# A change to a kernel

A Trainium2 kernel in Tile. Each change is traced through the code before it is run; then its result is given, and at the end why.

## The inputs

From the reference program:

~~~python
D_MODEL = 1024
BATCH = 1
SEQ = 256
DEPTH = 1
HEAD_DIM = 64
Q_BLOCK = 128
A_HEADS = 4
IDX_HEADS = 4
IDX_DIM = 32
DSA_TOPK = 256
B_HEADS = 4
N_NSA_KV = 6
CMP_BLOCK = 32
CMP_STRIDE = 16
CMP_HIDDEN = 256
SLC_BLOCK = 64
SLC_TOPN = 16
WINDOW = 512
FORCE_SCORE = 1e9
C_HEADS = 4
C_VDIM = 2 * HEAD_DIM
N_BUCKETS = 32
MAX_DISTANCE = 128
N_BIAS_HEADS = A_HEADS + B_HEADS + C_HEADS
N_EXPERTS = 32
TOP_K = 4
D_FF = D_MODEL
SWIGLU_LIMIT = 7.0
SWIGLU_ALPHA = 1.702
DN_ALPHA = (2 * DEPTH) ** 0.25
DN_BETA = (8 * DEPTH) ** -0.25
LN_EPS = 1e-5
A_W = A_HEADS * HEAD_DIM
B_W = B_HEADS * HEAD_DIM
C_W = C_HEADS * C_VDIM
IN_SIZES = (A_HEADS * HEAD_DIM, HEAD_DIM, HEAD_DIM,
            IDX_HEADS * IDX_DIM, IDX_DIM, IDX_HEADS,
            B_HEADS * HEAD_DIM, N_NSA_KV * HEAD_DIM, 3 * B_HEADS,
            C_HEADS * 2 * HEAD_DIM, C_HEADS * 2 * HEAD_DIM, C_W,
            3 * D_MODEL)
D_IN = sum(IN_SIZES)
kernel_name = "hybrid_dsa_nsa_diff_moe_deepnorm_adaln"
def setup_inputs(seed: int = 0) -> dict:
    key = jax.random.key(seed)
    ks = jax.random.split(key, 32)
    L, D = DEPTH, D_MODEL
    cmp_in = CMP_BLOCK * HEAD_DIM
    return {
        "x": _normal(ks[0], (BATCH, SEQ, D), 1.0),
        "c": _normal(ks[1], (BATCH, D), 1.0),
        "rel_bias": _normal(ks[2], (N_BUCKETS, N_BIAS_HEADS), 0.5),
        "mod_attn_w": _normal(ks[3], (L, D, 3 * D), 0.1 * D ** -0.5),
        "mod_attn_b": _normal(ks[4], (L, 3 * D), 0.02),
        "w_in": _normal(ks[5], (L, D, D_IN), D ** -0.5),
        "cmp_pos": _normal(ks[6], (L, 2, CMP_BLOCK, HEAD_DIM), 0.1),
        "cmp_w1": _normal(ks[7], (L, 2, cmp_in, CMP_HIDDEN), cmp_in ** -0.5),
        "cmp_w2": _normal(ks[8], (L, 2, CMP_HIDDEN, HEAD_DIM), CMP_HIDDEN ** -0.5),
        "diff_lambda": _normal(ks[9], (L, 4, HEAD_DIM), 0.1),
        "diff_norm_g": 1.0 + _normal(ks[10], (L, C_VDIM), 0.02),
        "w_branch_a": _normal(ks[11], (L, A_W, D), A_W ** -0.5),
        "w_branch_b": _normal(ks[12], (L, B_W, D), B_W ** -0.5),
        "w_branch_c": _normal(ks[13], (L, C_W, D), C_W ** -0.5),
        "w_out": _normal(ks[14], (L, D, D), DN_BETA * D ** -0.5),
        "ln1_g": 1.0 + _normal(ks[15], (L, D), 0.02),
        "ln1_b": _normal(ks[16], (L, D), 0.02),
        "mod_ffn_w": _normal(ks[17], (L, D, 3 * D), 0.1 * D ** -0.5),
        "mod_ffn_b": _normal(ks[18], (L, 3 * D), 0.02),
        "router_w": _normal(ks[19], (L, D, N_EXPERTS), D ** -0.5),
        "router_b": _normal(ks[20], (L, N_EXPERTS), 0.01),
        "exp_w_gu": _normal(ks[21], (L, N_EXPERTS, D, 2 * D_FF), D ** -0.5),
        "exp_b_gu": _normal(ks[22], (L, N_EXPERTS, 2 * D_FF), 0.02),
        "exp_w_down": _normal(ks[23], (L, N_EXPERTS, D_FF, D), DN_BETA * D_FF ** -0.5),
        "exp_b_down": _normal(ks[24], (L, N_EXPERTS, D), 0.02),
        "ln2_g": 1.0 + _normal(ks[25], (L, D), 0.02),
        "ln2_b": _normal(ks[26], (L, D), 0.02),
    }
def setup_inputs(seed=0):
    import zlib
    import numpy as np
    out = dict(_drawn_inputs(seed))
    spreads = {}
    factors = {'cmp_pos': 3.288,
     'diff_lambda': 5.356,
     'diff_norm_g': 6.158,
     'router_b': 4.155,
     'exp_b_gu': 8.0,
     'exp_b_down': 6.38,
     'ln2_g': 2.801,
     'ln2_b': 2.803}
    for name, (base, spread) in spreads.items():
        noise = np.random.default_rng([zlib.crc32(name.encode()), seed]).standard_normal(out[name].shape)
        drawn = base * np.exp(spread * noise) if base else spread * noise
        out[name] = __import__('jax').numpy.asarray(drawn.astype(out[name].dtype))
    for name, factor in factors.items():
        out[name] = (out[name] * factor).astype(out[name].dtype)
    return out
~~~

## The kernel

This version passes the check below. Parts that the changes do not touch are left out, as marked.

~~~python
import math
from contextlib import ExitStack
import numpy as np
import concourse.bass as bass
import concourse.tile as tile
from concourse import mybir
F32 = mybir.dt.float32
F32R = mybir.dt.float32r
I32 = mybir.dt.int32
AF = mybir.ActivationFunctionType
OP = mybir.AluOpType
AX = mybir.AxisListType
S = 256
D = 1024
NE = 32
LAM_INIT = 0.2
ALPHA = 2.0 ** 0.25
# ... lines 18 to 23 left out
RAW_BUFS = 5
AHEAD = 4
CONSTS = {}
def _constants():
# ... lines 28 to 46 left out
    at, arrays = 0, []
    for name, a in parts:
# ... lines 49 to 51 left out
        arrays.append(a)
# ... lines 53 to 64 left out
class Stream:
    def __init__(self, nc, pool, ahead):
        self.nc, self.pool, self.ahead = nc, pool, ahead
        self.todo, self.highs, self.lows, self.parts, self.at = [], 0, 0, {}, {}
        self.extra = None
    def raw(self, ap, n=2048):
        r = self.pool.tile([128, 2048], F32, tag="raw", name="raw", bufs=RAW_BUFS)
        self.nc.sync.dma_start(out=r[:, :n], in_=ap)
        return r
    def tile(self, tag, half=None):
        if self.extra is not None and half % 7 < 3:
            return self.extra.tile([128, 1024], F32R, tag=tag + "2", name=tag, bufs=3)
        return self.pool.tile([128, 1024], F32R, tag=tag, name=tag, bufs=4)
    def add(self, key, get, n=2048):
        self.at[key] = len(self.todo)
        self.todo.append((key, get, n))
    def high(self, last):
        while self.highs <= min(last, 2 * len(self.todo) - 1):
# ... lines 83 to 85 left out
            if s == 0:
                self.cur = self.raw(get(), n)
# ... lines 88 to 93 left out
    def low(self, last):
        while self.lows <= min(last, self.highs - 1):
            part = self.parts[self.lows]
            src, hi, _, m = part
# ... lines 98 to 104 left out
    def use(self, key, s):
# ... lines 106 to 108 left out
        _, hi, lo, m = self.parts.pop(h)
        return lambda a, w: (hi[:, a:a + w], lo[:, a:a + w])
def body(tc, A, taps=None):
    nc = tc.nc
    ctx = ExitStack()
    V, ACT, PE, POOL = nc.vector, nc.scalar, nc.tensor, nc.gpsimd
    with ctx:
        wp = ctx.enter_context(tc.tile_pool(name="w", bufs=1))
        cp = ctx.enter_context(tc.tile_pool(name="const", bufs=1))
        psp = ctx.enter_context(tc.tile_pool(name="ps", bufs=8, space=bass.MemoryType.PSUM))
        dp = ctx.enter_context(tc.tile_pool(name="dram", bufs=1, space=bass.MemoryType.DRAM))
        ctx.enter_context(tc.manual_schedule(engines={mybir.EngineType.PE, mybir.EngineType.SP, mybir.EngineType.Pool}))
        W = Stream(nc, wp, 3)
# ... lines 122 to 133 left out
        cst = cp.tile([128, A["cst"].shape[1]], F32, name="cst")
        def C(name, rows=128):
            at, n = CONSTS[name]
            return cst[:rows, at:at + n]
        eps = cp.tile([128, 1], F32, name="eps")
        V.memset(eps, EPS)
# ... lines 140 to 142 left out
        def s8(shape, name, dt=F32):
            return cp.tile(shape, dt, tag="s8", name=name, bufs=6)
        g2d = dp.tile([1, D], F32, name="g2d")
        p1 = ExitStack()
        with p1:
            q = p1.enter_context(tc.tile_pool(name="p1", bufs=1))
            def s4(name, shape=(128, D)):
                return q.tile(list(shape), F32, tag="s4", name=name, bufs=8)
            def s2(name, shape=(128, 512), dt=F32):
                return q.tile(list(shape), dt, tag="s2", name=name, bufs=11)
            def s1(name, shape):
                return q.tile(list(shape), F32, tag="s1", name=name, bufs=7)
            def s15(name, shape=(128, 384)):
                return q.tile(list(shape), F32, tag="s15", name=name, bufs=9)
# ... lines 157 to 159 left out
            POOL.dma_start(out=mb, in_=A["moda_b"])
            crow = s4("crow")
            nc.sync.dma_start(out=crow, in_=A["crow"].partition_broadcast(128))
            xT = s8([128, 8, S], "xT")
            moda = {0: W.raw(A["moda"][0])}
            nc.sync.dma_start(out=xT[:, 0:2], in_=A["xT"][:, 0:2])
            wg1 = {0: W.raw(A["wg1"][0], 1504)}
            srow = s4("srow")
            ACT.activation(srow, crow, AF.Tanh, scale=0.5)
# ... lines 169 to 177 left out
            POOL.memset(tab, 1.0)
            def small_loads():
                nc.sync.dma_start(out=ccol, in_=A["ccol"])
                nc.sync.dma_start(out=cst, in_=A["cst"])
                nc.sync.dma_start(out=tab[0:32], in_=A["rel"])
                nc.sync.dma_start(out=onehot, in_=A["onehot"])
                nc.sync.dma_start(out=pos, in_=A["cpos"])
                for dup in range(2):
                    nc.sync.dma_start(out=w2[:, :, :, dup], in_=A["cw2"])
                nc.sync.dma_start(out=dl, in_=A["dlam"].partition_broadcast(128))
                nc.sync.dma_start(out=gC, in_=A["dnorm"].partition_broadcast(128))
                nc.sync.dma_start(out=rw, in_=A["rw"])
                nc.sync.dma_start(out=rb, in_=A["rb"].partition_broadcast(128))
# ... lines 191 to 193 left out
            hh = s8([128, 8, S], "hh", F32R)
            hl = s8([128, 8, S], "hl", F32R)
            g1 = [ps() for _ in range(7)]
            g1w = {}
            def g1_prepare(k):
                r = moda.pop(k) if k in moda else W.raw(A["moda"][k])
                w = wg1.pop(k) if k in wg1 else W.raw(A["wg1"][k], 1504)
                if k in (2, 4, 6):
                    nc.sync.dma_start(out=xT[:, k:k + 2], in_=A["xT"][:, k:k + 2])
# ... lines 203 to 205 left out
                for s in (1, 0):
                    V.tensor_tensor_reduce(out=junk, in0=r[:, s * D:(s + 1) * D], in1=srow, scale=0.5,
# ... lines 208 to 211 left out
                ACT.activation(ht, xT[:, k], AF.Identity, scale=sc1[:, k:k + 1], bias=mod[:, k:k + 1])
                ACT.activation(hh[:, k], ht, AF.Copy)
                V.tensor_sub(hl[:, k], ht, hh[:, k].bitcast(F32))
                for half, pieces in enumerate((
# ... lines 216 to 220 left out
                )):
                    hi, lo = W.tile("hi"), W.tile("lo")
# ... lines 223 to 231 left out
            def g1_multiply(k):
                for half in range(2):
                    hi, lo = g1w.pop((k, half))
                    for n in range(7):
                        blk = 7 * half + n
                        o = g1[blk // 2][:, (blk % 2) * 256:(blk % 2) * 256 + 256]
                        c = slice(n * 128, (n + 1) * 128)
# ... lines 239 to 244 left out
            ACT.activation(scol, ccol, AF.Tanh, scale=0.5)
            V.scalar_tensor_tensor(scol, scol, 1.0, ccol, op0=OP.add, op1=OP.mult)
            V.tensor_scalar(scol, scol, 0.5, None, op0=OP.mult)
            W.add("u0", lambda: A["wu0"], 1664)
            for u in range(4):
                W.add(("c", u), lambda u=u: A["wck"][u] if u < 2 else A["wcv"][u - 2])
                W.add(("cmp", u), lambda u=u: A["cw1"][u // 2, u % 2])
            for u in range(12):
                W.add(("mg", u), lambda u=u: A["wmg"][u])
            for name, u in (("br", 0), ("br", 1), ("out", 0), ("br", 2), ("out", 1), ("br", 3), ("out", 2), ("out", 3)):
                W.add((name, u), lambda name=name, u=u: A["w" + name][u])
            W.ensure(2)
            qT = s8([128, 8, S], "qT")
# ... lines 258 to 265 left out
            ACT.activation(qT[:, 0], g1[0][:, 256:512], AF.Copy, scale=0.125)
# ... lines 267 to 272 left out
            POOL.dma_start(out=kv[64:128, 0, 0:255], in_=kvt[0:64, 0, 0:255])
            POOL.dma_start(out=kv[0:64, 1], in_=kvt[64:128, 1])
            ACT.activation(qT[:, 1:3], bank(1), AF.Copy, scale=0.125)
            V.tensor_copy(kT[:, 1:3], bank(6))
            ACT.activation(qT[:, 3:5], bank(2), AF.Copy, scale=0.125)
            ACT.activation(qT[:, 5:7], bank(3), AF.Copy, scale=0.125)
            vpad = s4("vpad", (128, 2, 448))
            POOL.memset(vpad, 0.0)
# ... lines 281 to 283 left out
            for s in range(2):
                w = W.use("u0", s)
                for i in range(2):
                    t = slice(i * 128, (i + 1) * 128)
# ... lines 288 to 296 left out
            POOL.dma_start(out=bd, in_=brow)
            POOL.dma_start(out=skew, in_=bd[:, None, :].to_broadcast([12, 128, 384]))
            src = skew[:]
            def bias_tile(f):
                t = s4("bias", (128, 4, 256))
                POOL.dma_start(out=t, in_=bass.AP(tensor=src.tensor, offset=src.offset + 127 + f * 4 * 128 * 384,
                                                  ap=[[383, 128], [128 * 384, 4], [1, 256]]))
                return t
            for i in range(2):
# ... lines 306 to 308 left out
                ACT.activation(bg[:, i], bb[i][:, 196:208].rearrange("p (h c) -> p h c", h=4), AF.Tanh, scale=0.5)
# ... lines 310 to 312 left out
            for h in range(4):
                b = ps()
                rows = slice(32 * h, 32 * h + 32)
                mm(b[:, 0:128], ix[rows, 0, 0:128], ix[rows, 1, 0:128], True, True, tile_position=(32 * h, 0))
                mm(b[:, 128:384], ix[rows, 0, 128:256], ix[rows, 1, :], True, True, tile_position=(32 * h, 0))
                t = s15("isc")
                ACT.activation(t, b[:, 0:384], AF.Relu, scale=32 ** -0.5)
                isc.append(t)
# ... lines 321 to 330 left out
            def take(rounds):
                for _ in range(rounds):
                    for i, wk in enumerate((work[:, 0:128], work[:, 128:384])):
                        V.max(out=m8[i], in_=wk)
                    for i, wk in enumerate((work[:, 0:128], work[:, 128:384])):
                        V.match_replace(out=wk, in_to_replace=m8[i], in_values=wk, imm_value=TAKEN)
            blks = []
            for j in range(2):
# ... lines 339 to 345 left out
                blks.append(bs)
            hb = ps()
            def compress(u):
                j, kh = divmod(u, 2)
                for s in range(2):
                    w = W.use(("cmp", u), s)
                    for k4 in range(4):
                        x = blks[j][:, 8 * kh + 4 * s + k4].rearrange("p r n -> p (r n)")
                        for n, part in enumerate(w(k4 * 256, 256)):
# ... lines 355 to 359 left out
            for u in range(2):
                for s in range(2):
                    w = W.use(("c", u), s)
# ... lines 363 to 373 left out
            for u in range(2):
                for s in range(2):
                    w = W.use(("c", 2 + u), s)
                    if u == 0:
                        ACT.activation(ckT[:, 2 * s:2 * s + 2], bk[s].rearrange("p (a t) -> p a t", a=2), AF.Copy)
                    for i in range(2):
                        t = slice(i * 128, (i + 1) * 128)
# ... lines 381 to 398 left out
            POOL.memset(hidv, 0.0)
            vc = s1("vc", (128, 2, 128))
            POOL.memset(vc, 0.0)
            Pc = s1("Pc", (128, 2, 4, 32))
            POOL.memset(Pc, 0.0)
# ... lines 404 to 408 left out
            def compressed_1():
# ... lines 410 to 413 left out
                ACT.activation(gt, gt, AF.Tanh, scale=math.sqrt(2.0 / math.pi))
# ... lines 415 to 430 left out
            def compressed_4():
                for e in range(2):
                    b = ps()
                    rows = slice(64 * e, 64 * e + 64)
                    for i in range(2):
                        for pr in range(2):
                            mm(b[:, i * 32 + pr * 16:i * 32 + pr * 16 + 15], qT[rows, 2 + pr, i * 128:(i + 1) * 128],
                               kc[rows, 0:15], True, True, tile_position=(64 * e, 0))
# ... lines 439 to 444 left out
                V.tensor_tensor(P3, P3, cm.rearrange("p i h -> p (i h)")[:, :, None].to_broadcast([128, 8, 15]),
                                OP.subtract)
                ACT.activation(P3, P3, AF.Exp)
            def compressed_5():
                V.tensor_reduce(cs, Pc[:, :, :, 0:15], axis=AX.X, op=OP.add)
                V.tensor_scalar(cs, cs, 1e-30, None, op0=OP.max)
                V.reciprocal(cs, cs)
# ... lines 452 to 459 left out
            tgx = s8([128, 4, 512], "tgx")
            gbank = {}
            def gate_half(u, s):
                w = W.use(("mg", u), s)
# ... lines 464 to 471 left out
            def gate_out(u):
                t = tgx[:, u] if u < 4 else s2("tg")
                ACT.activation(t, gbank.pop(u), AF.Tanh, scale=0.5)
                tg[u // 3, u % 3] = t
            R = {}
            def mod_row(r0, bias_row, done):
                state = {}
                def half(n):
                    if n == 0:
                        state["a"] = s4("acc")
                        POOL.memset(state["a"], 0.0)
                        POOL.dma_start(out=state["a"][0:1, :], in_=A["rows"][bias_row:bias_row + 1])
                    if n % 2 == 0:
                        state["r"] = W.raw(A["modg"][r0 + n // 2])
                    V.scalar_tensor_tensor(state["a"], state["r"][:, (n % 2) * D:(n % 2 + 1) * D], scol[:, n:n + 1],
                                           state["a"], op0=OP.mult, op1=OP.add)
                def total():
                    for n in range(2):
                        b = ps()
                        mm(b, C("ones"), state["a"][:, n * 512:(n + 1) * 512], True, True)
                        done(b, slice(n * 512, (n + 1) * 512))
                return [lambda n=n: half(n) for n in range(8)] + [total]
            def row(i):
                t = s4("row")
                POOL.dma_start(out=t, in_=A["rows"][i].partition_broadcast(128))
# ... lines 497 to 508 left out
            def gate2_done(b, c):
                if c.start == 0:
                    R["g2"] = s4("g2")
                V.tensor_scalar(R["g2"][:, c], b, 1.0, None, op0=OP.add)
                if c.start:
                    nc.sync.dma_start(out=g2d, in_=R["g2"][0:1])
            rowtasks = (mod_row(12, 3, gate2_done) + mod_row(0, 0, g1h_done) + mod_row(8, 2, scale_done)
                        + mod_row(4, 1, shift_done))
            oh = s8([128, 8, S], "oh", F32R)
            ol = s8([128, 8, S], "ol", F32R)
            LEFT, RIGHT = slice(0, 128), slice(128, 384)
# ... lines 520 to 522 left out
            def lam_begin():
                for e in range(2):
                    V.tensor_tensor_reduce(out=dj, in0=dl[:, e * 128:e * 128 + 64],
                                           in1=dl[:, e * 128 + 64:e * 128 + 128],
                                           scale=1.0, scalar=0.0, op0=OP.mult, op1=OP.add, accum_out=lam[:, e:e + 1])
                ACT.activation(lam, lam, AF.Exp)
            def lam_end():
                V.scalar_tensor_tensor(lam[:, 0:1], lam[:, 0:1], -1.0, lam[:, 1:2], op0=OP.mult, op1=OP.add)
                V.tensor_scalar(lam[:, 0:1], lam[:, 0:1], LAM_INIT, None, op0=OP.subtract)
                V.tensor_scalar(gC, gC, 1.0 - LAM_INIT, None, op0=OP.mult)
            class Map:
                def __init__(self, qb, base, kt, bt):
                    self.qb, self.base, self.kt, self.bt = qb, base, kt, bt
                def scores(self):
                    self.b = ps()
                    rows = slice(self.base, self.base + 64)
                    for i, a in SIDES:
                        mm(self.b[:, a], qT[rows, self.qb, i * 128:(i + 1) * 128], self.kt[rows, 0:128 * (i + 1)],
                           True, True, tile_position=(self.base, 0))
                def exps(self):
                    self.P = s15("P")
                    self.sm = q.tile([128, 2], F32, tag="sm", name="sm", bufs=6)
                    self.nm = q.tile([128, 2], F32, tag="nm", name="nm", bufs=6)
                    bt = self.bt()
                    for i, a in SIDES:
                        V.tensor_tensor_reduce(out=self.P[:, a], in0=self.b[:, a], in1=bt[i], scale=-1.0, scalar=-NEG,
                                               op0=OP.add, op1=OP.min, accum_out=self.nm[:, i:i + 1])
                        ACT.activation(self.P[:, a], self.P[:, a], AF.Exp, bias=self.nm[:, i:i + 1], scale=-1.0,
                                       accum_out=self.sm[:, i:i + 1])
                def weigh(self):
                    V.reciprocal(self.sm, self.sm)
                    self.factor()
                def factor(self):
                    for i, a in SIDES:
                        POOL.tensor_scalar(self.P[:, a], self.P[:, a], self.sm[:, i:i + 1], None, op0=OP.mult)
# ... lines 558 to 563 left out
            class PairMap(Map):
# ... lines 565 to 571 left out
                def product(self):
# ... lines 573 to 575 left out
                    a = slice(128 * self.v + 64 * (1 - self.e), 128 * self.v + 64 * (1 - self.e) + 128)
# ... lines 577 to 592 left out
            class Second(Map):
# ... lines 594 to 601 left out
                def product(self):
                    if self.h == 0:
                        oc.extend([ps(), ps()])
                    c = slice(self.h * 128, (self.h + 1) * 128)
# ... lines 606 to 610 left out
            bias = {1: bias_tile(1), 0: bias_tile(0)}
            combined = {}
            def combine(h):
                cb = s15("cb")
                POOL.tensor_tensor(cb[:, LEFT], bias[0][:, h, 128:256], work[:, LEFT], OP.add)
                POOL.tensor_tensor(cb[:, RIGHT], bias[0][:, h, 0:256], work[:, RIGHT], OP.add)
                combined[h] = cb
            def plain(f, h):
                return lambda: (bias[f][:, h, 128:256], bias[f][:, h, 0:256])
# ... lines 620 to 622 left out
            for pr in range(2):
                o = {}
                for n, (v, e) in enumerate(((1, 0), (1, 1), (2, 0), (2, 1))):
                    maps.append(PairMap(2 + pr, e, kT[:, v], plain(1, 2 * pr + e), v, o, n == 0, n == 3,
                                        bg[:, :, 2 * pr + e, v], 2 + pr))
            for pr in range(2):
                o = {}
                for e in range(2):
                    maps.append(PairMap(pr, e, kT[:, 0], chosen(2 * pr + e), 0, o, e == 0, e == 1, None, pr))
# ... lines 632 to 640 left out
            for h in range(4):
                before.setdefault(6 + h, []).append(lambda h=h: combine(h))
            before.setdefault(9, []).append(lambda: bias.__setitem__(2, bias_tile(2)))
            halves = [(u, s) for u in range(12) for s in range(2)]
            n_maps = len(maps)
            pending = None
            for step in range(n_maps + 4):
# ... lines 648 to 660 left out
                if halves:
                    u, s = halves.pop(0)
# ... lines 663 to 676 left out
            ACT.activation(ss, ss, AF.Sqrt, bias=eps[:], scale=1.0 / 128)
            V.reciprocal(ss, ss)
            on = [s2("on"), s2("on")]
            def rest(n):
                nonlocal pending
                for _ in range(n):
# ... lines 683 to 685 left out
                    if halves:
                        u, s = halves.pop(0)
# ... lines 688 to 693 left out
            for i in range(2):
                for h in range(4):
                    c = slice(h * 128, (h + 1) * 128)
                    V.scalar_tensor_tensor(on[i][:, c], oc[i][:, c], ss[:, i, h:h + 1], gC, op0=OP.mult, op1=OP.mult)
            rest(1)
            for i in range(2):
# ... lines 700 to 703 left out
                t = slice(i * 128, (i + 1) * 128)
                ACT.activation(oh[:, 4:8, t], b3, AF.Copy)
                V.tensor_sub(ol[:, 4:8, t], b3, oh[:, 4:8, t].bitcast(F32))
            rest(len(halves))
            rest(1)
            for u in range(12):
                W.add((0, u), lambda u=u: A["wexp"][0, u])
            yb, mt = {}, {}
            def branches(dq):
                banks = [ps(), ps(), ps()]
                for s in range(2):
                    w = W.use(("br", dq), s)
                    for g, (k0, k1) in enumerate(((0, 2), (2, 4), (4, 8))):
# ... lines 717 to 735 left out
            def output(dq):
# ... lines 737 to 739 left out
                w = [W.use(("out", dq), s) for s in range(2)]
                for i in range(2):
                    t = slice(i * 128, (i + 1) * 128)
# ... lines 743 to 760 left out
            h2T = s8([128, 8, S], "h2T")
            tokh = s8([128, 2, D], "tokh", F32R)
            tokl = s8([128, 2, D], "tokl", F32R)
            x1 = s8([128, 2, D], "x1")
            lg = sm("lg", (128, 2, 32))
            r_, h2_, st_ = [], [], []
            lgp = ps()
            for i in range(2):
                xr, r = s4("xr"), x1[:, i]
                POOL.dma_start(out=xr, in_=A["x"][i])
                r_.append((xr, r))
                st_.append([q.tile([128, w], F32, tag=f"st{w}", name=f"st{w}", bufs=2) for w in (12, 2, 2)])
            for i in range(2):
                xr, r = r_[i]
                st, mv, rs = st_[i]
                for n in range(2):
                    c = slice(n * 512, (n + 1) * 512)
                    V.tensor_mul(r[:, c], yo[i][n], R["g1h"][:, c])
                    V.scalar_tensor_tensor(r[:, c], xr[:, c], ALPHA, r[:, c], op0=OP.mult, op1=OP.add)
                    V.bn_stats(out=st[:, n * 6:n * 6 + 6], in_=r[:, c])
                V.bn_aggr(out=mv, in_=st)
                ACT.activation(rs[:, 0:1], mv[:, 1:2], AF.Sqrt, bias=eps[:])
                V.reciprocal(rs[:, 0:1], rs[:, 0:1])
                V.scalar_tensor_tensor(rs[:, 1:2], mv[:, 0:1], -1.0, rs[:, 0:1], op0=OP.mult, op1=OP.mult)
                ACT.activation(r, r, AF.Identity, bias=rs[:, 1:2], scale=rs[:, 0:1])
            for i in range(2):
                xr, r = r_[i]
# ... lines 788 to 790 left out
                h2_.append(h2)
# ... lines 792 to 812 left out
            V.tensor_tensor(ex, lg, v8[:, :, 0:1].to_broadcast([128, 2, 32]), OP.subtract)
# ... lines 814 to 831 left out
            V.reciprocal(es, es)
# ... lines 833 to 838 left out
            for i in range(2):
                POOL.tensor_tensor(x1[:, i], x1[:, i], R["ln1g"], OP.mult)
                POOL.tensor_tensor(x1[:, i], x1[:, i], R["ln1b"], OP.add)
        mp = ctx.enter_context(tc.tile_pool(name="moe", bufs=1))
        W.extra = mp
        ctx.enter_context(tc.manual_schedule(engines={mybir.EngineType.DVE, mybir.EngineType.Activation}))
        def t2k(name, bufs, dt=F32):
            return mp.tile([128, 512], dt, tag=name, name=name, bufs=bufs)
        def choose(sel, cols, iota, src, p):
            for i in range(2):
                POOL.tensor_scalar(sel[:, i, cols], C(iota), src[:, i, p:p + 1], None, op0=OP.is_equal)
        first, side, last, turn = {}, {}, {}, {}
        def at(table, t, f):
            table.setdefault(t, []).append(f)
# ... lines 853 to 855 left out
        class Group:
# ... lines 857 to 860 left out
            def choose(self):
                w, n = self.wide is not None, self.narrow is not None
                self.X = self.X or (s8([128, 8, 256], "X0", F32R),
                                    mp.tile([128, 8, 128], F32R, tag="X1", name="X1", bufs=2))
                self.sel = mp.tile([128, 2, 256], F32R, tag="sel", name="sel", bufs=2)
                self.selT = mp.tile([128, 2, 256], F32R, tag="selT", name="selT", bufs=2)
                self.wsl = mp.tile([128, 2], F32, tag="wsl", name="wsl", bufs=2)
                if w:
                    choose(self.sel, slice(0, 128), self.iota, self.src, self.wide)
                if n:
                    choose(self.sel, slice(128 * w, 128 * w + 128), "iota_dup", self.src, self.narrow)
            def gather(self, t, c2, s):
# ... lines 873 to 881 left out
                k = slice(2 * c2, 2 * c2 + 2)
# ... lines 883 to 901 left out
            def weights(self, t):
                n = len(self.cols)
                b = ps()
                for s, p in enumerate(self.cols):
# ... lines 906 to 918 left out
            def plan(self, t, gathers, rest):
                at(side, t, self.choose)
                for n, x in enumerate(gathers):
# ... lines 922 to 924 left out
        acc = []
        class Expert:
            def __init__(self, G, key, p, wide, bias, t0):
                self.G, self.key, self.wide, self.bias, self.t0 = G, key, wide, bias, t0
                self.slot = int(G.wide is not None and not wide)
                self.gm, self.th, self.act, self.fold, self.y = {}, {}, {}, {}, {}
            def step(self, h):
                u, s = divmod(h, 2)
                w = W.use((self.key, u), s)
                X, wide = self.G.X, self.wide
                if u < 8:
                    c, kh = divmod(u, 2)
                    if kh == 0 and s == 0:
                        self.b = ps()
                        mm(self.b, self.bias, bgu[:, c * 512:(c + 1) * 512], True, False)
# ... lines 940 to 952 left out
                else:
# ... lines 954 to 958 left out
                    for k2 in range(2):
                        hi, lo = w(k2 * 512, 512)
                        a = slice((2 * s + k2) * 128, (2 * s + k2 + 1) * 128)
                        st, end = (kh, s, k2) == (0, 0, 0), (kh, s, k2) == (1, 1, 1)
                        mm(y, ah[:, a], hi, st, False)
# ... lines 964 to 968 left out
            def gate(self, f, v, width, t):
                gm, th = self.gm[f], self.th[f] = t2k("gm", 2), t2k("th", 2)
                def begin():
                    V.tensor_scalar(gm[:, :width], v, 7.0, None, op0=OP.min)
                    ACT.activation(th[:, :width], gm[:, :width], AF.Tanh, scale=0.851)
# ... lines 974 to 1021 left out
            def leave(self, n):
# ... lines 1023 to 1025 left out
                at(side, t, lambda: ACT.activation(yh, y, AF.Copy, scale=wsl))
                at(side, t + 1, lambda: V.scalar_tensor_tensor(yl, y, wsl, yh.bitcast(F32), op0=OP.mult,
                                                               op1=OP.subtract))
                def scatter():
                    for i in range(2):
                        for yy in (yh, yl):
                            mm(acc[i][n], self.G.selT[:, self.slot, i * 128:(i + 1) * 128], yy, False, False)
                at(turn, t + 1, scatter)
        def sweep(experts, total, base):
            for t in range(total + 2):
                run(first, t)
                W.high(base + t + AHEAD + 1)
                run(side, t)
                W.low(base + t + AHEAD)
# ... lines 1040 to 1045 left out
        key = mp.tile([128, 32], F32, name="key")
        kj = mp.tile([128, 32], F32, name="kj")
        kcol = mp.tile([128, 2], F32, name="kcol")
        perm = mp.tile([128, 32], F32, name="perm")
        permr = mp.tile([128, 2, 32], F32R, name="permr")
        one0 = mp.tile([128, 1], F32R, name="one0")
        order = mp.tile([1, 33], I32, name="order")
        ppT = mp.tile([64, S], F32, name="ppT")
        pq = mp.tile([128, 2, 64], F32, name="pq")
        bgu = s8([64, 2048], "bgu", F32R)
        bdn = mp.tile([64, D], F32, tag="gacc", name="bdn")
        V.tensor_copy(one0, C("id32")[:, 0:1])
        bgr = s8([64, 2048], "bgr")
        for s in range(2):
            POOL.dma_start(out=bgr[32 * s:32 * s + 32, :], in_=A["bgu"])
        POOL.dma_start(out=bdn[32:64, 0:D], in_=A["bdn"])
        ACT.activation(bgu, bgr, AF.Copy)
        V.tensor_sub(bgu[32:64], bgr[32:64], bgu[32:64].bitcast(F32))
        def sort_1():
            V.scalar_tensor_tensor(key, cnt, 32.0, C("key"), op0=OP.mult, op1=OP.add)
            V.scalar_tensor_tensor(kj, key, 1.0, C("id32"), op0=OP.mult, op1=OP.mult, accum_out=kcol[:, 0:1])
            V.scalar_tensor_tensor(kj, key, kcol[:, 0:1], C("ones")[:, 0:32], op0=OP.is_gt, op1=OP.mult,
                                   accum_out=kcol[:, 1:2])
            V.tensor_scalar(perm, C("iota32"), kcol[:, 1:2], None, op0=OP.is_equal)
            V.tensor_copy(permr[:, 0], perm)
            V.tensor_scalar(permr[:, 1], perm, 0.5, None, op0=OP.mult)
            V.tensor_reduce(order[:, 32:33], cnt[0:1, :], axis=AX.X, op=OP.max)
        def sort_2():
            b = ps()
            mm(b[0:1, 0:32], C("row", 32), perm[0:32], True, True)
            z = ps()
            for i in range(2):
                PE.transpose(z[:64, i * 128:(i + 1) * 128], pp[:, i], C("ident"))
            def out():
                V.tensor_copy(order[:, 0:32], b[0:1, 0:32])
                ACT.activation(ppT, z[:64, 0:256], AF.Copy)
            at(side, 1, out)
        def sort_3():
            for s in range(2):
                b = ps()
                rows = slice(32 * s, 32 * s + 32)
                for i in range(2):
                    mm(b[:, i * 32:i * 32 + 32], ppT[rows, i * 128:(i + 1) * 128], perm[rows], True, True,
                       tile_position=(32 * s, 0))
                at(side, 3, lambda s=s, b=b: V.tensor_copy(pq[:, :, 32 * s:32 * s + 32],
                                                           b[:, 0:64].rearrange("p (i e) -> p i e", i=2)))
        def sort_4():
            acc.extend([[ps(), ps()], [ps(), ps()]])
            for i in range(2):
                for n in range(2):
                    mm(acc[i][n], ppT[32:64, i * 128:(i + 1) * 128], bdn[32:64, n * 512:(n + 1) * 512], True, False,
                       tile_position=(32, 0))
        at(side, 0, sort_1)
        at(turn, 0, sort_2)
        at(turn, 2, sort_3)
        at(turn, 4, sort_4)
        def rank_of(p):
            return nc.sync.value_load(order[0:1, p:p + 1], min_val=0, max_val=NE - 1)
        def add_units(key, p):
            state = {}
            def get(u):
                if "r" not in state:
                    state["r"] = rank_of(p)
                return A["wexp"][bass.ds(state["r"], 1), u].rearrange("a p c -> p (a c)")
            for u in range(12):
                W.add((key, u), lambda u=u: get(u))
        groups = [G0] + [Group(pq, a, a + 15) for a in range(1, 16)] + [Group(pq, None, 31)]
        places = [(G0, 0, True)]
        for G in groups[1:]:
            if G.wide is not None:
                places.append((G, G.wide, True))
            if G.narrow is not None:
                places.append((G, G.narrow, False))
        experts = []
        for n, (G, p, wide) in enumerate(places):
            if n:
                add_units(p, p)
            col = one0[0:64] if n == 0 else permr[0:64, 0 if wide else 1, p:p + 1]
            experts.append(Expert(G, p, p, wide, col.to_broadcast([64, 128]), 24 * n))
        for n, (G, p, wide) in enumerate(places):
            nxt = groups.index(G) + 1
            if nxt < len(groups) and (n == 0 or not wide):
                t = 24 * n
                if n == 0:
                    groups[nxt].plan(t + 4, [t + x for x in (6, 8, 10, 12, 14, 16, 18, 20)], t + 29)
# ... lines 1131 to 1136 stand in the diff
                add_units(("more", p), p)
                G = Group(pq, p, None, "iota_hi")
                G.X = groups[15].X
# ... lines 1140 to 1151 stand in the diff
            for n in range(2):
                c = slice(n * 512, (n + 1) * 512)
                V.tensor_mul(r[:, c], acc[i][n], g2[:, c])
                V.scalar_tensor_tensor(r[:, c], x1[:, i, c], ALPHA, r[:, c], op0=OP.mult, op1=OP.add)
# ... lines 1156 to 1167 stand in the diff
    o = {}
    x = f["x"][0]
    o["x"] = c(x.reshape(2, 128, D))
    o["xT"] = c(x.T.reshape(8, 128, S).transpose(1, 0, 2))
    o["crow"] = c(f["c"].reshape(D))
    o["ccol"] = c(f["c"].reshape(8, 128).T)
    ma = f["mod_attn_w"][0]
    o["moda"] = c(ma[:, :2048].T.reshape(2, 8, 128, D).transpose(1, 2, 0, 3).reshape(8, 128, 2048))
    o["moda_b"] = c(f["mod_attn_b"][0, :2048].reshape(16, 128).T)
    mf = f["mod_ffn_w"][0]
    rows_w = [ma[:, 2048:], mf[:, :1024], mf[:, 1024:2048], mf[:, 2048:]]
    o["modg"] = c(np.concatenate([w.reshape(4, 2, 128, D).transpose(0, 2, 1, 3).reshape(4, 128, 2048) for w in rows_w]))
    bf = f["mod_ffn_b"][0]
    o["rows"] = c(np.stack([f["mod_attn_b"][0, 2048:], bf[:1024], bf[1024:2048], bf[2048:],
                            f["ln1_g"][0], f["ln1_b"][0], f["ln2_g"][0], f["ln2_b"][0]]))
    w = f["w_in"][0]
    at = np.cumsum([0, 256, 64, 64, 128, 32, 4, 256, 384, 12, 512, 512, 512, 3072])
    aq, ak, av, iq, ik, iw, bq, bkv, bg, cq, ck, cv, mg = [w[:, a:b] for a, b in zip(at[:-1], at[1:])]
    kvs = [bkv[:, i * 64:(i + 1) * 64] for i in range(6)]
    o["wg1"] = c(np.concatenate([iq, aq, bq, cq, kvs[0], kvs[1], ik, ak, kvs[2], kvs[4]], 1).reshape(8, 128, 1504))
    def kmaj(a):
        return a.reshape(-1, 128, a.shape[1]).transpose(1, 0, 2).reshape(128, -1)
    o["wu0"] = c(kmaj(np.concatenate([av, kvs[3], kvs[5], iw, bg], 1)))
    o["wck"] = c(np.stack([kmaj(ck[:, u * 256:(u + 1) * 256]) for u in range(2)]))
    o["wcv"] = c(np.stack([kmaj(cv[u * 512:(u + 1) * 512]) for u in range(2)]))
    o["wmg"] = c(np.stack([kmaj(mg[:, g * D + d * 256:g * D + d * 256 + 256]) for d in range(4) for g in range(3)]))
    o["cpos"] = c(f["cmp_pos"][0].reshape(2, 16, 128).transpose(2, 0, 1))
    o["cw1"] = c(f["cmp_w1"][0].reshape(2, 2, 8, 128, 256).transpose(0, 1, 3, 2, 4).reshape(2, 2, 128, 2048))
    o["cw2"] = c(f["cmp_w2"][0].reshape(2, 2, 128, 64).transpose(2, 0, 1, 3))
    o["dlam"] = c(f["diff_lambda"].reshape(256))
    o["dnorm"] = c(f["diff_norm_g"].reshape(128))
    wb = np.concatenate([f["w_branch_a"][0], f["w_branch_b"][0], f["w_branch_c"][0]])
    o["wbr"] = c(np.stack([kmaj(wb[:, d * 256:(d + 1) * 256]) for d in range(4)]))
    o["wout"] = c(np.stack([kmaj(f["w_out"][0][d * 256:(d + 1) * 256]) for d in range(4)]))
    o["rel"] = c(f["rel_bias"])
    o["onehot"] = _buckets()
    o["cst"] = _constants()
    o["rw"] = c(f["router_w"][0].reshape(8, 128, 32).transpose(1, 0, 2))
    o["rb"] = c(f["router_b"].reshape(32))
    o["bgu"] = c(f["exp_b_gu"][0].reshape(32, 2, 512, 2).transpose(0, 1, 3, 2).reshape(32, 2048))
    o["bdn"] = c(f["exp_b_down"][0])
    wx = np.empty((NE, 12, 128, 4, 512), np.float32)
    wx[:, :8] = f["exp_w_gu"][0].reshape(NE, 2, 4, 128, 2, 512, 2).transpose(0, 4, 6, 1, 3, 2, 5).reshape(NE, 8, 128, 4, 512)
    wx[:, 8:] = f["exp_w_down"][0].reshape(NE, 2, 4, 128, 2, 512).transpose(0, 1, 4, 3, 2, 5).reshape(NE, 4, 128, 4, 512)
    o["wexp"] = wx.reshape(NE, 12, 128, 2048)
    return o
def kernel(**inputs):
    import concourse.bacc as _bacc
    import concourse.tile as _tile
    from concourse.bass_utils import run_bass_kernel_spmd as _run
    nc = _bacc.Bacc("TRN2", target_bir_lowering=False, num_devices=1)
    arrays, aps = {}, {}
    for name, a in layouts(inputs).items():
        arrays[f"in_{name}"] = a
        aps[name] = nc.dram_tensor(f"in_{name}", a.shape, mybir.dt.from_np(a.dtype), kind="ExternalInput").ap()
    aps["out"] = nc.dram_tensor("out", (2, 128, D), F32, kind="ExternalOutput").ap()
    with _tile.TileContext(nc) as tc:
        body(tc, aps)
    r = _run(nc, [arrays], core_ids=[0])
    return r.results[0]["out"].reshape(1, S, D)
~~~

## The check

Each version is built for the chip and then run in the instruction-level simulator with its race detector on. The run must end, and the outputs must be finite and agree with the reference within bounds. A version can fail by a data race, a semaphore race, a deadlock, NaN or inf, wrong values, a read of memory that it has not written, or a refusal by the build. The simulator fills memory that was never written with NaN and refuses most reads of bytes that still belong to an earlier tile. Tile gives a tile its slot at its first write; tiles of one tag take their slots in the order in which the code first writes them, while other ready work may be reordered; a deadlock over slots is found when the kernel is built.

## Change 1, to the kernel above

~~~diff
--- before.py
+++ after.py
@@ -1131,6 +1131,12 @@
                 else:
                     groups[nxt].plan(t - 4, [t + x for x in (0, 2, 4, 6, 8, 10, 12, 14)], t + 29)
         sweep(experts, 24 * len(experts), 2 * W.at[0, 0])
+        lnr = s8([128, 2048], "lnr")
+        lng, lnb = lnr[:, :D], lnr[:, D:]
+        nc.sync.dma_start(out=lng, in_=A["rows"][6].partition_broadcast(128))
+        nc.sync.dma_start(out=lnb, in_=A["rows"][7].partition_broadcast(128))
+        g2 = mp.tile([128, D], F32, tag="gacc", name="g2")
+        nc.sync.dma_start(out=g2, in_=g2d.partition_broadcast(128))
         most = nc.values_load(order[0:1, 32:33], min_val=0, max_val=S)
         with tc.If(most > CAP):
             for p in range(8):
@@ -1140,12 +1146,7 @@
                 G.now()
                 more = Expert(G, ("more", p), p, True, permr[0:64, 0, p:p + 1].to_broadcast([64, 128]), 0)
                 sweep([more], 24, 2 * W.at[("more", p), 0])
-        g2 = mp.tile([128, D], F32, tag="gacc", name="g2")
-        nc.sync.dma_start(out=g2, in_=g2d.partition_broadcast(128))
-        lnr = W.pool.tile([128, 2048], F32, tag="raw", name="raw", bufs=RAW_BUFS)
-        lng, lnb = lnr[:, :D], lnr[:, D:]
-        nc.sync.dma_start(out=lng, in_=A["rows"][6].partition_broadcast(128))
-        nc.sync.dma_start(out=lnb, in_=A["rows"][7].partition_broadcast(128))
+        r_ = []
         for i in range(2):
             r = W.pool.tile([128, 2048], F32, tag="raw", name="raw", bufs=RAW_BUFS)[:, :D]
             st, mv, rs = (mp.tile([128, w], F32, tag=f"st{w}", name=f"st{w}", bufs=2) for w in (12, 2, 2))
@@ -1156,12 +1157,22 @@
                 V.bn_stats(out=st[:, n * 6:n * 6 + 6], in_=r[:, c])
             V.bn_aggr(out=mv, in_=st)
             ACT.activation(rs[:, 0:1], mv[:, 1:2], AF.Sqrt, bias=eps[:])
+            r_.append((r, mv, rs))
+        for i in range(2):
+            r, mv, rs = r_[i]
             V.reciprocal(rs[:, 0:1], rs[:, 0:1])
-            V.scalar_tensor_tensor(rs[:, 1:2], mv[:, 0:1], -1.0, rs[:, 0:1], op0=OP.mult, op1=OP.mult)
-            ACT.activation(r, r, AF.Identity, bias=rs[:, 1:2], scale=rs[:, 0:1])
-            V.tensor_mul(r, r, lng)
-            V.tensor_add(r, r, lnb)
-            nc.sync.dma_start(out=A["out"][i], in_=r)
+            if i == 0:
+                V.scalar_tensor_tensor(rs[:, 1:2], mv[:, 0:1], -1.0, rs[:, 0:1], op0=OP.mult, op1=OP.mult)
+            for n in range(2):
+                c = slice(n * 512, (n + 1) * 512)
+                if i == 0:
+                    ACT.activation(r[:, c], r[:, c], AF.Identity, bias=rs[:, 1:2], scale=rs[:, 0:1])
+                    POOL.tensor_tensor(r[:, c], r[:, c], lng[:, c], OP.mult)
+                    POOL.tensor_tensor(r[:, c], r[:, c], lnb[:, c], OP.add)
+                else:
+                    V.scalar_tensor_tensor(r[:, c], r[:, c], mv[:, 0:1], lng[:, c], op0=OP.subtract, op1=OP.mult)
+                    V.scalar_tensor_tensor(r[:, c], r[:, c], rs[:, 0:1], lnb[:, c], op0=OP.mult, op1=OP.add)
+                (nc.sync if i else nc.scalar).dma_start(out=A["out"][i][:, c], in_=r[:, c])
 def layouts(inp):
     f = {k: np.asarray(v) for k, v in inp.items()}
     c = np.ascontiguousarray
~~~

### Trace

1. The hunks in order.
 - Hunk 1, after `sweep(experts, ...)`: a new `lnr = s8([128, 2048], "lnr")`, tag "s8", 8 KiB per partition, 6 slots, filled by two SP DMAs from `A["rows"]`. `g2` (tag "gacc", pool `mp`) and its DMA from `g2d` move ahead of `tc.If`.
 - Hunk 2: `g2` and the "raw"-tag `lnr` are removed from after the `If`, and `r_ = []` is added.
 - Hunk 3: the tail loop is split in two. Loop one runs multiply, residual, stats, aggregate and Sqrt for i = 0, 1 and appends `(r, mv, rs)`. Loop two normalises and stores. Tags touched are "raw", "st12" and "st2".
 - Still hunk 3: for i = 0 the normalise and affine step keeps its Identity on ACT, now by halves, and its multiply and add move from DVE to Pool. For i = 1 it becomes two DVE `scalar_tensor_tensor` per half. Stores are split by 512 columns, on ACT's queue for i = 0 and SP's for i = 1.

2. Slots for `lnr` under "s8". The tiles needed through the fallback are `tokh` and `tokl` (gather sources, by their names; the gather lines are left out), `x1` (read by the tail), `bgu` (read by `mm(self.b, self.bias, bgu...)`) and X0 of `groups[15]`, because of `G.X = groups[15].X`. That is five, and `lnr` is the sixth of `bufs=6`. `bgr` is last read at `V.tensor_sub(bgu[32:64], bgr[32:64], ...)`, long before. X0 tiles of earlier groups are last read in the main sweep, ahead of the `lnr` DMAs in program order. If `groups[16]` writes an X0, its last reads also lie in the sweep. The fallback assigns `G.X` before use, so `self.X or (...)` makes no new X0. Six fit six.

3. `g2` under "gacc". `mp` has `bufs=1` and no override is given, so there is one slot. Its printed earlier tile is `bdn`, last read by `mm(acc[i][n], ppT[32:64, ...], bdn[32:64, ...])` in `sort_4` at turn 4. That precedes the end of the sweep. Could the fallback write another "gacc" tile while `g2` holds the slot? Parts of `Group` and `Expert` are left out, so this cannot be settled. The printed lines show no such tile.

4. Who fills `lng`, `lnb` and `g2` before their reads? The DMAs fill `lnr[:, :D]`, `lnr[:, D:]` and all 1024 columns of `g2`, each by partition broadcast. `g2d` is written at `nc.sync.dma_start(out=g2d, in_=R["g2"][0:1])` in the first phase. The readers use the same names, and Tile's tracked dependencies supply the waits. Coverage is complete.

5. Slots of "st2", run by hand. The line is `st, mv, rs = (mp.tile([128, w], F32, tag=f"st{w}", name=f"st{w}", bufs=2) for w in (12, 2, 2))`. The widths 12, 2, 2 give the tags "st12", "st2", "st2". So `mv` and `rs` share one tag with two slots in all, not two each.
 - Trip i = 0: `V.bn_aggr(out=mv, in_=st)` first writes mv0, which takes st2 slot 0. `ACT.activation(rs[:, 0:1], mv[:, 1:2], AF.Sqrt, ...)` first writes rs0, which takes slot 1.
 - Trip i = 1: `V.bn_aggr` first writes mv1, the third "st2" tile. It needs slot 0 or slot 1.
 Are mv0 and rs0 released by then?

6. Remaining readers of the first pair. `r_.append((r, mv, rs))` carries them into loop two. There `V.reciprocal(rs[:, 0:1], rs[:, 0:1])`, the `scalar_tensor_tensor` into `rs[:, 1:2]` reading `mv[:, 0:1]`, and the ACT Identity with `bias=rs[:, 1:2], scale=rs[:, 0:1]` all use mv0 or rs0. A release depends on all accessors of the tile. mv0 therefore ends only at that loop-two `scalar_tensor_tensor`, and rs0 only at the second half's Identity. Both come after the whole of loop one.

7. Could the scheduler run those accesses ahead of mv1's write? `ctx.enter_context(tc.manual_schedule(engines={mybir.EngineType.DVE, mybir.EngineType.Activation}))` stands before this tail and stays open in `ctx`. DVE thus keeps code order: bn_aggr for mv0, the i = 1 multiplies and stats, bn_aggr for mv1, then the reciprocal of rs0. The bn_aggr for mv1 waits for a slot. The release of mv0 waits for a later DVE instruction, behind that very bn_aggr. The release of rs0 waits for that DVE work and ACT after it. The cycle closes inside DVE's own stream.

8. Does the old code have the same count? There the i = 0 reciprocal, the `rs[:, 1:2]` product and the Identity all stood inside trip 0, so mv0 and rs0 ended before trip 1's bn_aggr. Two slots sufficed. The first-phase layer norm uses the same tags with two slots and also finishes `ACT.activation(r, r, AF.Identity, ...)` inside each trip before the next `bn_aggr`, although its tiles are declared earlier for both i. Declaration takes no slot; the first write does. That agrees with the count of two.

9. The other two tags of the tail. "st12" has st0 and st1 in two slots, which is enough. "raw" has 5 slots: two for `r`, with `lnr` gone from it, and the streamed units consumed by the sweep. No shortage there.

10. Operands of loop two. The Pool `tensor_tensor` operands `r`, `lng` and `lnb` are all SBUF tiles, so the Trainium skill's SBUF page, which says every engine but TensorE may write SBUF, and its PSUM rule against GpSimd are both met. On DVE, `mv[:, 0:1]` and `rs[:, 0:1]` are fp32 [P, 1] scalars of one dtype. All operands start at partition 0.

11. Values, had it run. For i = 1 the first instruction gives (r − mean)·g, the second (that)·rstd + b. This equals (r − mean)·rstd·g + b, and `rs[:, 1:2]` is not read for i = 1. For i = 0 the bias is −mean·rstd, then multiply and add. The halves 0:512 and 512:1024 cover every column and each store follows its half. Arithmetic is unchanged up to rounding.

12. Ranking. The unseen users of "gacc" leave only a possibility. The "st2" shortage is certain on every schedule that DVE's fixed order permits: three tiles must be live in two slots. It is a cycle over slots, found when the kernel is built, before any value, race or NaN can be met. The forecast is a deadlock at `V.bn_aggr` for i = 1.

Verdict before the run: it deadlocks (chance of passing: 3 in 100).

### Result

The version deadlocked.

~~~text
DeadlockException: Deadlock detected!
Tile st2_17551 (needed by I-17559, InstBNStatsAggregate from kernel.py::1158) is waiting for a slot of tag 'st2' (without tag= or offset=, a tile's tag is its name) of pool 'moe' (bufs=2); all of that tag's slots are held by st2_17539, st2_17540.
If the tiles on a line above must be live at the same time, raise bufs= for their tag or give some of them another tag.
  line 1235, in kernel: with _tile.TileContext(nc) as tc:
~~~

## Trying a fix

Steps 5 to 7 found this fault. The message's st2_17551 is mv1, needed by the i = 1 `V.bn_aggr`; the holders st2_17539 and st2_17540 are mv0 and rs0. With the loops split as in change 1, a repair must hold two mean/scale pairs at once; one tile per pair does it within two slots.

~~~diff
--- before.py
+++ after.py
@@ -1150,5 +1150,6 @@
         for i in range(2):
             r = W.pool.tile([128, 2048], F32, tag="raw", name="raw", bufs=RAW_BUFS)[:, :D]
-            st, mv, rs = (mp.tile([128, w], F32, tag=f"st{w}", name=f"st{w}", bufs=2) for w in (12, 2, 2))
+            st, mr = (mp.tile([128, w], F32, tag=f"st{w}", name=f"st{w}", bufs=2) for w in (12, 4))
+            mv, rs = mr[:, 0:2], mr[:, 2:4]
             for n in range(2):
                 c = slice(n * 512, (n + 1) * 512)
~~~

Each pass now first writes one `st4` tile, so both passes fit its two slots and every use in loop two keeps its data. Two 16-byte slots replace two 8-byte ones, and padding to 32 bytes should leave the total unchanged. Column slices keep mean and scale apart. The remaining risk is a hidden fault in the Pool steps or the split stores, but the message names no shortage of "s8" or "gacc", which are written earlier. Chance of passing: 88 in 100.

The patched version passed the check.

The pass confirms that one `st4` tile per trip cures the shortage; the patched version was not run on a chip. The patch gives up no part of the change and adds no slot, but `mv` and `rs` of a trip now leave their slot together. The pass does not measure the space total, so the padding estimate stays unproven beyond the fact that the build fits. The tail needs no other mend.

## Why change 1 failed

The rule that decides the case is that a first write needs a free slot of its tag, and a slot comes free only after the last use of its tile. The message shows the first half, since it finds all slots of the tag held; the second half rests on where the last uses of the holders stand in the code, behind the waiting write in DVE's fixed order. The earlier kernel kept trip 0's last uses inside trip 0, before the next `bn_aggr`.

On a chip. The build stops while the instructions are being ordered, so no program exists and nothing reaches a chip.

The trace in hindsight. Steps 5 to 7 decided it. Step 8 is right that, in code order, the first-phase layer norm "also finishes `ACT.activation(r, r, AF.Identity, ...)` inside each trip before the next `bn_aggr`"; the printed `manual_schedule` for that phase names PE, SP and Pool, not DVE or Activation. The code order is as stated, but there it does not bind those two engines. The count of two slots stands.

The failing run left open the values of step 11. The patched version keeps the moved `g2` and `lnr`, and it was built and run, so its pass answers the `gacc` doubt of step 3, which rested on left-out lines: neither move runs short of slots. It also keeps the arithmetic of step 11, whose values now pass the check.

To carry over. When a loop under a manual engine order is split so that tiles of one trip outlive the next trip's first writes, count the live tiles per tag, expanding formatted tag names, against `bufs`.
